# A change to a kernel

A Trainium2 kernel in Tile. Each change is traced through the code before it is run; then its result is given, and at the end why.

## The inputs

From the reference program:

~~~python
D_MODEL = 2048
BATCH = 1
SEQ = 256
DEPTH = 1
MIX_WIDTH = D_MODEL
ATTN_HEAD_DIM = 128
ATTN_WIDTH = MIX_WIDTH // 2
ATTN_HEADS = ATTN_WIDTH // ATTN_HEAD_DIM
MOBA_BLOCK = 256
MOBA_TOPK = 3
MOBA_QCHUNK = 32
REL_BUCKETS = 32
REL_MAX_DIST = 128
SSM_WIDTH = MIX_WIDTH - ATTN_WIDTH
SSM_HEAD_DIM = 64
SSM_HEADS = SSM_WIDTH // SSM_HEAD_DIM
SSM_GROUPS = 2
SSM_HEADS_PER_GROUP = SSM_HEADS // SSM_GROUPS
SSM_STATE = 128
SSM_CONV = 4
SSM_CHUNK = 128
SSM_CONV_CH = SSM_WIDTH + 2 * SSM_GROUPS * SSM_STATE
IN_COLS = 3 * ATTN_WIDTH + SSM_WIDTH + SSM_CONV_CH + SSM_HEADS
FFN_HIDDEN = 256 * (-(-8 * D_MODEL // (3 * 256)))
FFN_CONV = 3
NORM_EPS = 1e-6
NEG = -1e30
kernel_name = 'hybrid_moba_ssd_convffn'
_drawn_inputs = setup_inputs
def setup_inputs(seed: int = 0) -> dict:
    key = jax.random.key(seed)
    ks = jax.random.split(key, 18)
    f32 = jnp.float32
    def normal(k, shape, scale):
        return jax.random.normal(k, shape, f32) * scale
    def gain(k, width):
        return 1.0 + normal(k, (DEPTH, width), 0.02)
    x = normal(ks[0], (BATCH, SEQ, D_MODEL), 1.0)
    rel_bias = normal(ks[1], (REL_BUCKETS, ATTN_HEADS), 0.5)
    ln_mix_pre = gain(ks[2], D_MODEL)
    w_in = normal(ks[3], (DEPTH, D_MODEL, IN_COLS), D_MODEL ** -0.5)
    ssm_conv_w = normal(ks[4], (DEPTH, SSM_CONV, SSM_CONV_CH), SSM_CONV ** -0.5)
    ssm_conv_b = normal(ks[5], (DEPTH, SSM_CONV_CH), 0.02)
    dt0 = jnp.exp(jax.random.uniform(ks[6], (DEPTH, SSM_HEADS), f32, math.log(1e-3), math.log(1e-1)))
    dt_bias = dt0 + jnp.log(-jnp.expm1(-dt0))
    a_log = jnp.log(jax.random.uniform(ks[7], (DEPTH, SSM_HEADS), f32, 1.0, 16.0))
    d_skip = 1.0 + normal(ks[8], (DEPTH, SSM_HEADS), 0.1)
    ssm_norm_w = gain(ks[9], SSM_WIDTH)
    w_out = normal(ks[10], (DEPTH, MIX_WIDTH, D_MODEL), MIX_WIDTH ** -0.5)
    ln_mix_post = gain(ks[11], D_MODEL)
    ln_ffn_pre = gain(ks[12], D_MODEL)
    w_ffn_up = normal(ks[13], (DEPTH, D_MODEL, 2 * FFN_HIDDEN), D_MODEL ** -0.5)
    ffn_conv_w = normal(ks[14], (DEPTH, FFN_CONV, 2 * FFN_HIDDEN), FFN_CONV ** -0.5)
    ffn_conv_b = normal(ks[15], (DEPTH, 2 * FFN_HIDDEN), 0.02)
    w_ffn_down = normal(ks[16], (DEPTH, FFN_HIDDEN, D_MODEL), FFN_HIDDEN ** -0.5)
    ln_ffn_post = gain(ks[17], D_MODEL)
    return {'x': x, 'rel_bias': rel_bias, 'ln_mix_pre': ln_mix_pre, 'w_in': w_in,
            'ssm_conv_w': ssm_conv_w, 'ssm_conv_b': ssm_conv_b, 'dt_bias': dt_bias, 'a_log': a_log,
            'd_skip': d_skip, 'ssm_norm_w': ssm_norm_w, 'w_out': w_out, 'ln_mix_post': ln_mix_post,
            'ln_ffn_pre': ln_ffn_pre, 'w_ffn_up': w_ffn_up, 'ffn_conv_w': ffn_conv_w,
            'ffn_conv_b': ffn_conv_b, 'w_ffn_down': w_ffn_down, 'ln_ffn_post': ln_ffn_post}
def setup_inputs(seed=0):
    import zlib
    import numpy as np
    out = dict(_drawn_inputs(seed))
    spreads = {}
    factors = {'ssm_norm_w': 3.671,
     'ln_mix_post': 3.532,
     'ln_ffn_pre': 3.511,
     'ffn_conv_b': 3.477,
     'ln_ffn_post': 4.892}
    for name, (base, spread) in spreads.items():
        noise = np.random.default_rng([zlib.crc32(name.encode()), seed]).standard_normal(out[name].shape)
        drawn = base * np.exp(spread * noise) if base else spread * noise
        out[name] = jnp.asarray(drawn.astype(out[name].dtype))
    for name, factor in factors.items():
        out[name] = (out[name] * factor).astype(out[name].dtype)
    return out
~~~

## The kernel

This version passes the check below. Parts that the changes do not touch are left out, as marked.

~~~python
from contextlib import ExitStack
import numpy as np
import concourse.bass as bass
import concourse.tile as tile
from concourse import mybir
from concourse._compat import with_exitstack
F32 = mybir.dt.float32
F32R = mybir.dt.float32r
I32 = mybir.dt.int32
BF16 = mybir.dt.bfloat16
AF = mybir.ActivationFunctionType
ALU = mybir.AluOpType
AX = mybir.AxisListType
PSUM = bass.MemoryType.PSUM
DRAM = bass.MemoryType.DRAM
P = 128
D = 2048
S = 256
NT = S // P
KT = D // P
H = 8
SH = 16
SG = 2
FF = 5632
NF = FF // P
HALF = NF // 2
EPS = 1e-6
NEG = -1e30
QSCALE = 128.0 ** -0.5
UE = 1024
RELW = 384
RAWB = 4
SPLB = 4
WARM = 16
C3 = 88 + 24
PIECES = [(0, 256, 0), (1664, 2048, 1), (256, 640, 0), (640, 1152, 0), (1152, 1664, 0)]
V_MIXPOST, V_FFNPRE, V_FFNPOST, V_HEADS = 0, D, 2 * D, 3 * D
def f32(ap):
    return ap.bitcast(F32)
class Weights:
    def __init__(self, nc, pool, units):
        self.nc, self.pool, self.units = nc, pool, units
        self.fetched, self.ready, self.place = 0, [], {}
    def split(self, raw, hi, lo, i, s):
        nc = self.nc
        nc.sync.dma_start(out=raw[:, s], in_=self.units[i][:, s])
        nc.scalar.copy(hi[:, s], raw[:, s])
        nc.vector.tensor_tensor(lo[:, s], raw[:, s], f32(hi[:, s]), op=ALU.subtract)
    def tiles(self, i):
        raw = self.pool.tile([P, UE], F32, name="raw", tag="raw", bufs=RAWB)
        if i in self.place:
            hi, lo = self.place[i]
        else:
            hi, lo = (self.pool.tile([P, UE], F32R, name="w" + n, tag="w" + n, bufs=SPLB)
                      for n in ("hi", "lo"))
        self.ready.append((hi, lo))
        return raw, hi, lo, i
    def begin(self, n):
        self.fetched = n
        return [self.tiles(i) for i in range(n)]
    def fetch(self):
        while self.fetched < len(self.units):
            i = self.fetched
            self.fetched += 1
            self.split(*self.tiles(i), slice(0, UE))
            if i not in self.place:
                return
    def take(self):
        while not self.ready:
            self.fetch()
        return self.ready.pop(0)
@with_exitstack
def decoder_layer(ctx, tc, x, xT, win, wdt, wout, wup, wdown, relb, vec, cols, mconv, fconv,
                  consts, onehot, out):
    nc = tc.nc
    ctx.enter_context(nc.allow_non_contiguous_dma(reason="overlapping rows of the bias table"))
    pers = ctx.enter_context(tc.tile_pool(name="pers", bufs=1))
    wp = ctx.enter_context(tc.tile_pool(name="wp", bufs=1))
    acc = ctx.enter_context(tc.tile_pool(name="acc", bufs=4, space=PSUM))
    msc = ctx.enter_context(tc.tile_pool(name="msc", bufs=4, space=PSUM))
    aux = nc.gpsimd.dma_start
    def row_bcast(off, n):
        return bass.AP(tensor=vec.tensor, offset=vec.offset + off, ap=[[0, P], [1, n]])
    def psum(name):
        return msc.tile([P, 512], F32, name=name, tag="m")
    def tok(t):
        return slice(t * P, (t + 1) * P)
    def chunk(c):
        return slice(c * 512, (c + 1) * 512)
    def rsqrt(a, meanwhile=None):
        w = a.shape[-1]
        y, q, r = (pers.tile([P, w], F32, name="rs" + n, tag=f"rs{n}{w}", bufs=4) for n in "yqr")
        nc.gpsimd.tensor_tensor(y, a, mhalf[:, :w], op=ALU.pow)
        if meanwhile:
            meanwhile()
        if w == 1:
            nc.vector.scalar_tensor_tensor(q, y, a, y, op0=ALU.mult, op1=ALU.mult)
        else:
            nc.vector.tensor_tensor(q, y, y, op=ALU.mult)
            nc.vector.tensor_tensor(q, q, a, op=ALU.mult)
        nc.vector.tensor_scalar(q, q, -0.5, 1.5, op0=ALU.mult, op1=ALU.add)
        nc.vector.tensor_tensor(r, y, q, op=ALU.mult)
        return r
    def mean_rsqrt(src, inv):
        w = src.shape[-1]
        a = pers.tile([P, w], F32, name="rsa", tag=f"rsa{w}", bufs=4)
        nc.vector.tensor_scalar(a, src, inv, EPS, op0=ALU.mult, op1=ALU.add)
        return rsqrt(a)
    def early_sum(parts):
        a, b = (pers.tile([P, 1], F32, name="es" + n, tag="es" + n, bufs=2) for n in "ab")
        nc.vector.tensor_reduce(a, parts, axis=AX.X, op=ALU.add)
        nc.vector.tensor_scalar(b, a, 1.0 / D, EPS, op0=ALU.mult, op1=ALU.add)
        return b
    def late_rsqrt(part, early, meanwhile):
        a = pers.tile([P, 1], F32, name="rsa", tag="rsa1", bufs=4)
        nc.vector.tensor_scalar(a, part, 1.0 / D, early, op0=ALU.mult, op1=ALU.add)
        return rsqrt(a, meanwhile)
    def along_tokens(dst, rs):
        ps = psum("prb")
        for t in range(NT):
            nc.tensor.transpose(ps[:, tok(t)], rs[t].to_broadcast([P, P]), ident)
        nc.scalar.copy(dst, ps[:, :S])
    junk = pers.tile([P, 512], F32, name="junk")
    def square_sum(dst, src):
        nc.scalar.activation(junk, src, AF.Square, accum_out=dst)
    def split_evac(dst, k, ts, ps):
        hi, lo = dst[:, k, 0, ts], dst[:, k, 1, ts]
        nc.scalar.copy(hi, ps)
        nc.vector.tensor_tensor(lo, ps, f32(hi), op=ALU.subtract)
    def split_scaled(dst, k, ts, src, w):
        hi, lo = dst[:, k, 0, ts], dst[:, k, 1, ts]
        nc.scalar.activation(hi, src, AF.Copy, scale=w)
        nc.vector.scalar_tensor_tensor(lo, src, w, f32(hi), op0=ALU.mult, op1=ALU.subtract)
    def cols_part(ps, w, aT, k, j):
        s = tok(j)
        nc.tensor.matmul(ps, w[0][:, s], aT[:, k, :, :], start=(k == 0), stop=False)
        end[0] = nc.tensor.matmul(ps[:, :S], w[1][:, s], aT[:, k, 0, :], start=False,
                                  stop=(k == KT - 1)).ins
    def cols_tok(ps, w, aT, k, j, t):
        s = tok(j)
        both = ps.rearrange("p (b c) -> p b c", b=2)[:, :, tok(t)]
        nc.tensor.matmul(both, w[0][:, s], aT[:, k, :, tok(t)], start=(t == 0 and k == 0),
                         stop=False)
        if t == NT - 1:
            nc.tensor.matmul(ps[:, :S], w[1][:, s], aT[:, k, 0, :], start=False,
                             stop=(k == KT - 1))
    def cols_sum(dst, ps):
        nc.scalar.copy(dst, ps[:, S:])
        nc.vector.tensor_tensor(dst, ps[:, :S], dst, op=ALU.add)
    pending, end = [], [None]
    def defer(units, fn, *args):
        pending.append([units, fn, args])
    def tick():
        ws.fetch()
        for p in pending:
            p[0] -= 1
        due = [p for p in pending if p[0] <= 0]
        pending[:] = [p for p in pending if p[0] > 0]
        for _, fn, args in due:
            with tc.issue_after(end[0]):
                fn(*args)
    def cols_tile(ps, aT):
        for u in range(2):
            w = ws.take()
            for j in range(8):
                cols_part(ps, w, aT, u * 8 + j, j)
            tick()
    def cols_first(pss, aT, after):
        for k in range(KT):
            w = ws.take()
            for i, ps in enumerate(pss):
                cols_part(ps, w, aT, k, i)
            tick()
            after(k)
    def cols_pair(pss, aT):
        w = [[ws.take() for _ in pss] for _ in range(2)]
        for t in range(NT):
            for u in range(2):
                for j in range(8):
                    for i, ps in enumerate(pss):
                        cols_tok(ps, w[u][i], aT, u * 8 + j, j, t)
                if t == NT - 1:
                    for _ in pss:
                        tick()
    def col_psum():
        return acc.tile([P, 512], F32, name="pa", tag="a")
    def chunk_psums():
        return [acc.tile([P, 512], F32, name="pa", tag="a") for _ in range(NT)]
    def rows_part(ps, w, aT, k0, t, first, last):
        for j in range(2):
            s = chunk(j)
            a, b = aT[:, k0 + j, 0, tok(t)], aT[:, k0 + j, 1, tok(t)]
            nc.tensor.matmul(ps, a, w[0][:, s], start=(first and j == 0), stop=False)
            nc.tensor.matmul(ps, a, w[1][:, s], start=False, stop=False)
            end[0] = nc.tensor.matmul(ps, b, w[0][:, s], start=False,
                                      stop=(last and j == 1)).ins
    def rows_chunk(pss, aT, kts, first=True, last=True, done=None):
        n = len(kts)
        for i in range(n):
            w = ws.take()
            for t in range(NT):
                rows_part(pss[t], w, aT, kts[i], t, first and i == 0, last and i == n - 1)
            tick()
        if done:
            for t in range(NT):
                done(t, pss[t])
    def rows_staggered(pss, aT, kts, done, late, first=True):
        n = len(kts) - 8
        for i in range(n):
            w = ws.take()
            for t in range(NT):
                rows_part(pss[t], w, aT, kts[i], t, first and i == 0, False)
            tick()
        tail = [ws.take() for _ in range(8)]
        for t, order in ((0, range(8)), (1, (4, 5, 6, 7, 0, 1, 2, 3))):
            for o, j in enumerate(order):
                rows_part(pss[t], tail[j], aT, kts[n + j], t, first and n == 0 and o == 0, o == 7)
                if t == 1:
                    if j >= 4:
                        tick()
                    if o in late:
                        late[o]()
            done(t, pss[t])
    ws = Weights(nc, wp, [win[i] for i in range(win.shape[0])]
                 + [wout[i] for i in range(wout.shape[0])]
                 + [w for half in range(2)
                    for w in [wup[half * 88 + i] for i in range(88)]
                    + [wdown[half * 44 + i] for i in range(44)]])
    cstt = pers.tile([P, 2 * P + SH], F32, name="cst")
    ident, tri = (cstt[:, i * P:(i + 1) * P] for i in range(2))
    fold = cstt[:2 * SH, 2 * P:]
    ones = tri[:, P - 1:P]
    cw = pers.tile([P, 40], F32, name="cw")
    lnm, lnf, nw = cw[:, :KT], cw[:, KT:2 * KT], cw[:, 2 * KT:]
    mhalf = pers.tile([P, 2], F32, name="mhalf")
    nc.vector.memset(mhalf, -0.5)
    warm = pers.tile([P, 2], F32, name="warm")
    nc.scalar.activation(warm, mhalf, AF.Exp)
    rbc = pers.tile([P, S], F32, name="rbc", tag="rbc", bufs=1)
    zero = pers.tile([P, S], BF16, name="zero")
    nc.vector.memset(zero, 0.0)
    idle = psum("idle")
    for _ in range(WARM):
        nc.tensor.matmul(idle[:, :S], zero[:, :P], zero, start=True, stop=True)
    hT = pers.tile([P, KT, 2, S], F32R, name="hT", tag="h", bufs=1)
    with ExitStack() as mctx:
        mx = mctx.enter_context(tc.tile_pool(name="mx", bufs=1))
        mT = mx.tile([P, KT, 2, S], F32R, name="mT")
        with ExitStack() as actx:
            ax = actx.enter_context(tc.tile_pool(name="ax", bufs=1))
            dr = actx.enter_context(tc.tile_pool(name="dr", bufs=1, space=DRAM))
            xr = pers.tile([P, KT, S], F32, name="xr", tag="mm", bufs=1)
            nc.scalar.dma_start(out=cw, in_=cols)
            def load_x(g, n):
                nc.sync.dma_start(out=xr[:, g:g + n, :], in_=xT[:, g:g + n, :])
                for k in range(g, g + n):
                    split_scaled(hT, k, slice(0, S), xr[:, k, :], lnm[:, k:k + 1])
            wdr = ax.tile([P, KT, SH], F32, name="wdr")
            wd = ax.tile([P, KT, 2 * SH], F32R, name="wd")
            hv = ax.tile([P, 3, SH], F32, name="hv")
            mch = ax.tile([P, 12, 5], F32, name="mch")
            rb = ax.tile([33, H], F32, name="rb")
            oh = ax.tile([33, RELW], F32, name="oh", tag="rel", bufs=1)
            xsq = pers.tile([P, NT, D], F32, name="xsq", tag="xt", bufs=1)
            ssx = ax.tile([P, NT], F32, name="ssx")
            def load_small():
                nc.sync.dma_start(out=wdr, in_=wdt)
                nc.scalar.copy(wd[:, :, :SH], wdr)
                nc.vector.tensor_tensor(wd[:, :, SH:], wdr, f32(wd[:, :, :SH]), op=ALU.subtract)
                for dst, src in ((hv, row_bcast(V_HEADS, 48)), (mch, mconv), (cstt, consts),
                                 (rb, relb), (oh, onehot)):
                    nc.sync.dma_start(out=dst, in_=src)
                nc.vector.tensor_scalar(mch, mch, 0.5, None, op0=ALU.mult)
                nc.scalar.activation(aneg, hv[:, 1, :], AF.Exp)
                nc.vector.tensor_scalar(aneg, aneg, -1.0, None, op0=ALU.mult)
            def load_rows(t):
                nc.sync.dma_start(out=xsq[:, t, :], in_=x[0, tok(t), :])
                nc.scalar.activation(xsq[:, t, :], xsq[:, t, :], AF.Square,
                                     accum_out=ssx[:, t:t + 1])
            rr = ax.tile([P, NT], F32, name="rr")
            rh = ax.tile([P, NT], F32, name="rh")
            aneg = ax.tile([P, SH], F32, name="aneg")
            def token_rms():
                nc.vector.tensor_copy(rr, mean_rsqrt(ssx, 1.0 / D))
                nc.vector.tensor_scalar(rh, rr, 0.5, None, op0=ALU.mult)
# ... lines 286 to 295 left out
            def after(k):
                if k % 2 == 0 and k < 10:
                    load_x(6 + k, 2)
                elif k == 5:
                    load_small()
                elif k in (7, 9):
                    load_rows((k - 7) // 2)
                elif k == 13:
                    token_rms()
# ... lines 305 to 311 left out
            dsb = ax.tile([2 * SH, S], F32, name="dsb")
            nc.scalar.copy(dsb, pd)
            def small(name):
                return ax.tile([P, NT, SH], F32, name=name)
            dts, adt, acs, nacs = (small(n) for n in ("dts", "adt", "acs", "nacs"))
            dec, eacs = (ax.tile([P, SH], F32, name=n) for n in ("dec", "eacs"))
            rows = pers.tile([P, NT, SG, 8, P], F32, name="rows", tag="mm", bufs=1)
            acsT = ax.tile([2 * SH, NT, P], F32R, name="acsT")
            foldr = ax.tile([2 * SH, SH], F32R, name="foldr")
# ... lines 321 to 342 left out
            def decays():
                pc = psum("pc").rearrange("p (i c) -> p i c", c=SH)
                for t in range(NT):
                    nc.tensor.matmul(pc[:, t, :], tri, adt[:, t, :], start=True, stop=True)
                nc.tensor.matmul(pc[:, 2, :], ones.to_broadcast([P, P]), adt[:, 0, :], start=True,
                                 stop=True)
                nc.vector.tensor_copy(acs, pc[:, :NT, :])
                nc.vector.tensor_scalar(nacs, acs, -1.0, None, op0=ALU.mult)
                nc.vector.tensor_tensor(dec, pc[:, 2, :], acs[:, 0, :], op=ALU.subtract)
                nc.scalar.activation(dec, dec, AF.Exp)
                nc.scalar.activation(eacs, acs[:, 1, :], AF.Exp)
            def decay_rows():
                both = ax.tile([P, NT, 2, SH], F32R, name="both")
                hi, lo = both[:, :, 0, :], both[:, :, 1, :]
                nc.vector.tensor_copy(hi, acs)
                nc.vector.tensor_tensor(lo, acs, f32(hi), op=ALU.subtract)
                nc.vector.tensor_copy(foldr, fold)
                pat = psum("pat")
                for t in range(NT):
                    nc.tensor.transpose(pat[:2 * SH, tok(t)],
                                        f32(both[:, t, :, :].rearrange("p i h -> p (i h)")), ident)
                nc.vector.tensor_copy(acsT.rearrange("p t c -> p (t c)"), pat[:2 * SH, :S])
            def conv_mix(f, u, dst):
                wv = mch[:, f, :]
                c, th = (ax.tile([P, S], F32, name="cm" + n, tag="cv", bufs=5) for n in "ct")
                nc.vector.tensor_tensor(u, u, rbc, op=ALU.mult)
                nc.scalar.activation(c, u, AF.Identity, scale=wv[:, 3:4], bias=wv[:, 4:5])
                for sh in (1, 2, 3):
                    nc.vector.scalar_tensor_tensor(c[:, sh:], u[:, :S - sh], wv[:, 3 - sh:4 - sh],
                                                   c[:, sh:], op0=ALU.mult, op1=ALU.add)
                nc.scalar.activation(th, c, AF.Tanh)
                nc.vector.scalar_tensor_tensor(dst, th, 1.0, c, op0=ALU.add, op1=ALU.mult)
            bc = ax.tile([P, 4, S], F32, name="bc")
            xs = [ax.tile([P, 1024], F32, name=f"xs{t}") for t in range(NT)]
            btok = ax.tile([P, SG, P], F32, name="btok")
            cbT = ax.tile([P, NT, SG, P], F32, name="cbT")
            def b_and_c():
                pbt = psum("pbt").rearrange("p (g c) -> p g c", c=P)
                for g in range(SG):
                    nc.tensor.transpose(pbt[:, g, :], bc[:, g, :P], ident)
                nc.scalar.copy(btok, pbt[:, :SG, :])
                pcb = psum("pcb").rearrange("p (t g c) -> p t g c", t=NT, g=SG)
                for t in range(NT):
                    for g in range(SG):
                        nc.tensor.matmul(pcb[:, t, g, :], bc[:, g, tok(t)],
                                         bc[:, 2 + g, tok(t)], start=True, stop=True)
                mask = tri[:, None, None, :].to_broadcast([P, NT, SG, P])
                nc.vector.tensor_tensor(cbT, pcb, mask, op=ALU.mult)
            def x_tokens(f, xsT):
                px = psum("px")
                for t in range(NT):
                    nc.tensor.transpose(px[:, tok(t)], xsT[:, tok(t)], ident)
                for t in range(NT):
                    nc.scalar.copy(xs[t][:, tok(f)], px[:, tok(t)])
            def bias_rows():
                pr = psum("pr")
                nc.tensor.matmul(pr[:H, :RELW], rb, oh, start=True, stop=True)
                rv = ax.tile([H, RELW], F32, name="rv", tag="rel", bufs=1)
                nc.vector.tensor_copy(rv, pr[:H, :RELW])
                rd = dr.tile([H, RELW], F32, name="rd")
                aux(out=rd, in_=rv)
                aux(out=bias, in_=bass.AP(tensor=rd.tensor, offset=rd.offset,
                                          ap=[[1, P], [RELW, H], [1, S]]))
            bv = pers.tile([P, 2, D], F32, name="bv", tag="xt", bufs=1)
            bias = bv[:, 0, :].rearrange("p (h c) -> p h c", h=H)
            v = bv[:, 1, :].rearrange("p (t c) -> p t c", t=NT)
            def per_head(ap):
                return ap[:, :, None].to_broadcast([P, 8, 64])
            def heads(ap):
                return ap.rearrange("p (h d) -> p h d", d=64)
            prev = ax.tile([P, SG, 512], F32, name="prev")
# ... lines 414 to 430 left out
            def ssd_mask(g, i):
                for t in range(NT):
                    seg = rows[:, t, g, i:i + 2, :]
                    nc.vector.tensor_tensor(seg, seg,
                                            cbT[:, t, g, :][:, None, :].to_broadcast([P, 2, P]),
                                            op=ALU.mult)
            def ssd_inputs(t, g):
                hs = slice(g * 8, g * 8 + 8)
                xg = xs[t][:, chunk(g)]
                xc = ax.tile([P, 512], F32, name="xc", tag="xc", bufs=4)
# ... lines 441 to 443 left out
                if t == 0:
                    xd = ax.tile([P, 512], F32, name="xd", tag="xc", bufs=4)
# ... lines 446 to 448 left out
            def ssd_diag(t, g):
                xg = xs[t][:, chunk(g)]
                py = psum("py")
                for i in range(8):
                    nc.tensor.matmul(py[:, i * 64:(i + 1) * 64], rows[:, t, g, i, :],
                                     xcs[t, g][:, i * 64:(i + 1) * 64], start=True, stop=True)
                nc.vector.tensor_tensor(xg, xg, py, op=ALU.add)
                if t == 0:
                    pst = psum("pst")
                    nc.tensor.matmul(pst, btok[:, g, :], xcs[g], start=True, stop=True)
                    nc.scalar.copy(prev[:, g, :], pst)
            def ssd_off(g):
                xg = xs[1][:, chunk(g)]
                po = psum("po")
                nc.tensor.matmul(po, bc[:, 2 + g, tok(1)], prev[:, g, :], start=True, stop=True)
                yo = ax.tile([P, 512], F32, name="yo", tag="xc", bufs=4)
                nc.vector.tensor_tensor(heads(yo), heads(po),
                                        per_head(eacs[:, g * 8:g * 8 + 8]), op=ALU.mult)
                nc.vector.tensor_tensor(xg, xg, yo, op=ALU.add)
            xsTs = [ax.tile([P, S], F32, name="xsT", tag="xsT", bufs=4) for _ in range(4)]
# ... lines 469 to 490 left out
            def v_out(c):
                def fn(t, ps):
                    nc.scalar.activation(v[:, t, chunk(c)], ps, AF.Copy, scale=rr[:, t:t + 1])
                return fn
            for c in range(2):
                rows_chunk(chunk_psums(), hT, range(0, KT, 2), done=v_out(c))
            for f in range(4, 8):
                pa = col_psum()
                cols_tile(pa, hT)
                xsT = ax.tile([P, S], F32, name="xsT", tag="xsT", bufs=4)
# ... lines 501 to 508 left out
            def gate(c):
                def fn(t, ps):
                    sz = ax.tile([P, 512], F32, name="sz", tag="sz", bufs=2)
                    nc.scalar.activation(sz, ps, AF.Tanh, scale=rh[:, t:t + 1])
                    nc.vector.scalar_tensor_tensor(sz, sz, 1.0, ps, op0=ALU.add, op1=ALU.mult)
                    gate_norm(c, t, sz)
                return fn
            def gate_norm(c, t, sz):
                y = xs[t][:, chunk(c)]
                nc.vector.scalar_tensor_tensor(y, sz, rh[:, t:t + 1], y, op0=ALU.mult,
                                               op1=ALU.mult)
                sg = ax.tile([P, 1], F32, name="sg", tag="sg", bufs=2)
                square_sum(sg, y)
                rg = mean_rsqrt(sg, 1.0 / 512)
                nc.vector.tensor_scalar(y, y, rg, None, op0=ALU.mult)
                defer(3, gate_out, c, t)
            def gate_out(c, t):
                y = xs[t][:, chunk(c)]
                pt = psum("pyt").rearrange("p (j c) -> p j c", c=P)
                for j in range(4):
                    nc.tensor.transpose(pt[:, j, :], y[:, tok(j)], ident)
                for j in range(4):
                    k = c * 4 + j
                    split_scaled(mT, 8 + k, tok(t), pt[:, j, :], nw[:, k:k + 1])
            def logits(h, qT, kT):
# ... lines 534 to 536 left out
                pm = ax.tile([P, 3 * P], F32, name="pm", tag="pm", bufs=3)
# ... lines 538 to 540 left out
                st = ax.tile([P, 4], F32, name="st", tag="st", bufs=2)
# ... lines 542 to 552 left out
            def transposed(h, pm):
                pt = psum("ppt")
                for j, i in enumerate((0, 2, 1)):
                    nc.tensor.transpose(pt[:, tok(j)], pm[:, tok(i)], ident)
                pT = ax.tile([P, 3 * P], F32, name="pT", tag="pm", bufs=3)
                nc.scalar.copy(pT, pt[:, :3 * P])
                defer(1, values, h, pT)
            def values(h, pT):
                po = psum("pav")
                nc.tensor.matmul(po[:, :S], v[:, 0, tok(h)], pT[:, :S], start=True, stop=False)
                nc.tensor.matmul(po[:, :P], v[:, 1, tok(h)], pT[:, S:], start=False, stop=True)
                split_evac(mT, h, slice(0, S), po[:, S - 1::-1])
            def head(h):
                pq = col_psum()
                cols_tile(pq, hT)
                qT, kT = (ax.tile([P, S], F32, name=n, tag="qk", bufs=4) for n in ("qT", "kT"))
                cols_sum(kT, pq)
                nc.vector.scalar_tensor_tensor(qT, kT[:, ::-1], QSCALE, rbc[:, ::-1],
                                               op0=ALU.mult, op1=ALU.mult)
                pk = col_psum()
                cols_tile(pk, hT)
                cols_sum(kT, pk)
                nc.vector.tensor_tensor(kT, kT, rbc, op=ALU.mult)
                defer(2, logits, h, qT, kT)
            for h in range(2):
                head(h)
            for c in range(2):
                rows_chunk(chunk_psums(), hT, range(0, KT, 2), done=gate(c))
            for h in range(2, H):
                head(h)
            lo, hi = range(8, KT, 2), range(0, 8, 2)
            first = [chunk_psums() for _ in range(2)]
            for c in range(2):
                rows_chunk(first[c], mT, lo, last=False)
            assert not pending
        mm = pers.tile([P, NT, D], F32, name="mm", tag="mm", bufs=1)
        xt = pers.tile([P, NT, D], F32, name="xt", tag="xt", bufs=1)
        for t in range(NT):
            aux(out=xt[:, t, :], in_=x[0, tok(t), :])
        px = mctx.enter_context(tc.tile_pool(name="px", bufs=1))
        wpost = px.tile([P, D], F32, name="wpost")
        aux(out=wpost, in_=row_bcast(V_MIXPOST, D))
        lnrow = px.tile([P, D], F32, name="lnrow")
        aux(out=lnrow, in_=row_bcast(V_FFNPRE, D))
        own = [px.tile([P, 4, UE], F32R, name=f"own{c}") for c in "hl"]
        ws.place.update({C3 + i: (own[0][:, i, :], own[1][:, i, :]) for i in range(4)})
        ss = [[pers.tile([P, 4], F32, name=f"ss{n}{t}") for t in range(NT)] for n in range(3)]
        ss1 = pers.tile([P, NT, 4], F32, name="ss1")
        h2 = pers.tile([P, KT, 2, S], F32R, name="h2", tag="h", bufs=1)
        def post(c):
            def fn(t, ps):
                square_sum(ss[0][t][:, c:c + 1], ps)
                nc.vector.tensor_tensor(mm[:, t, chunk(c)], ps, wpost[:, chunk(c)], op=ALU.mult)
            return fn
        def last_post(t, ps):
            square_sum(ss[0][t][:, 3:4], ps)
            last = mm[:, t, chunk(3)]
            r = late_rsqrt(ss[0][t][:, 3:4], early[t], lambda: nc.vector.tensor_tensor(
                last, ps, wpost[:, chunk(3)], op=ALU.mult))
            if t == 1:
                for q in range(3):
                    hl = px.tile([P, 512], F32, name="hl", tag="hl", bufs=4)
                    nc.vector.scalar_tensor_tensor(hl, mwl[q], r, xl[q], op0=ALU.mult, op1=ALU.add)
                    features(t, q, hl)
            for q in ((0, 1, 2, 3), (3, 0, 1, 2))[t]:
                x1 = xt[:, t, chunk(q)]
                nc.vector.scalar_tensor_tensor(x1, mm[:, t, chunk(q)], r, x1, op0=ALU.mult,
                                               op1=ALU.add)
                if t == 0 or q == 3:
                    hl = px.tile([P, 512], F32, name="hl", tag="hl", bufs=4)
                    eng = nc.vector if t == 1 else nc.gpsimd
                    eng.tensor_tensor(hl, x1, lnrow[:, chunk(q)], op=ALU.mult)
                    hls.append(hl)
                    if t == 1:
                        features(t, q, hl)
            if t == 0:
                for q in range(3):
                    nc.gpsimd.tensor_tensor(xl[q], xt[:, 1, chunk(q)], xl[q], op=ALU.mult)
            else:
                second_rms()
        def weighted(q):
            nc.gpsimd.tensor_tensor(mwl[q], mm[:, 1, chunk(q)], lnrow[:, chunk(q)], op=ALU.mult)
        mwl = [wpost[:, chunk(q)] for q in range(3)]
        xl = [lnrow[:, chunk(q)] for q in range(3)]
        def features(t, q, hl):
            pt = psum("pxt").rearrange("p (j c) -> p j c", c=P)
            for j in range(4):
                nc.tensor.transpose(pt[:, j, :], hl[:, tok(j)], ident)
            split_evac(h2, slice(q * 4, q * 4 + 4), tok(t), pt)
        def second_rms():
            for t in range(NT):
                for q in range(4):
                    square_sum(ss1[:, t, q:q + 1], xt[:, t, chunk(q)])
            a = pers.tile([P, NT], F32, name="sum1")
            nc.vector.tensor_reduce(a, ss1, axis=AX.X, op=ALU.add)
            sums.append(mean_rsqrt(a, 1.0 / D))
        hls, sums = [], []
        for c in range(2):
            rows_chunk(first[c], mT, hi, first=False, done=post(c))
            weighted(c)
        both = list(lo) + list(hi)
        rows_chunk(chunk_psums(), mT, both, done=post(2))
        weighted(2)
        early = [early_sum(ss[0][t][:, :3]) for t in range(NT)]
        rows_staggered(chunk_psums(), mT, both, last_post,
                       {5: lambda: features(0, 0, hls[0]),
                        6: lambda: [features(0, q, hls[q]) for q in (1, 2)],
                        7: lambda: features(0, 3, hls[3])})
    fp = ctx.enter_context(tc.tile_pool(name="fp", bufs=1))
    fcv = fp.tile([P, 2 * NF, 4], F32, name="fcv")
    aux(out=fcv, in_=fconv)
    wpo = fp.tile([P, D], F32, name="wpo")
    aux(out=wpo, in_=row_bcast(V_FFNPOST, D))
    gT = fp.tile([P, HALF, 2, S], F32R, name="gT")
    fa = pers.tile([P, NT, D], F32, name="fa", tag="mm", bufs=1)
    rb2 = pers.tile([P, S], F32, name="rb2", tag="rbc", bufs=1)
    def conv_ffn(f, ps):
        wv = fcv[:, f, :]
        u, c = (fp.tile([P, S], F32, name="cf" + n, tag="cf", bufs=8) for n in "uc")
        cols_sum(u, ps)
        nc.vector.tensor_tensor(u, u, rb2, op=ALU.mult)
        nc.scalar.activation(c, u, AF.Identity, scale=wv[:, 2:3], bias=wv[:, 3:4])
        for sh in (1, 2):
            nc.vector.scalar_tensor_tensor(c[:, sh:], u[:, :S - sh], wv[:, 2 - sh:3 - sh],
                                           c[:, sh:], op0=ALU.mult, op1=ALU.add)
        return c
    fearly = []
    def fdone(half, c):
        def fn(t, ps):
            f = fa[:, t, chunk(c)]
            if half == 0:
                nc.scalar.copy(f, ps)
                return
            m = ps
            if c < 2:
                nc.vector.tensor_tensor(f, ps, f, op=ALU.add)
                m = f
            square_sum(ss[2][t][:, c:c + 1], m)
            def scale():
                nc.vector.tensor_tensor(f, m, wpo[:, chunk(c)], op=ALU.mult)
            if c < 3:
                scale()
                return
            r = late_rsqrt(ss[2][t][:, 3:4], fearly[t], scale)
            for i, (q, e, eng) in enumerate(PIECES):
                o, x1 = fa[:, t, q:e], xt[:, t, q:e]
                if eng:
                    nc.scalar.activation(o, o, AF.Copy, scale=r)
                    nc.gpsimd.tensor_tensor(x1, x1, o, op=ALU.add)
                else:
                    nc.vector.scalar_tensor_tensor(x1, o, r, x1, op0=ALU.mult, op1=ALU.add)
                (nc.sync if i % 2 else nc.scalar).dma_start(out=out[0, tok(t), q:e], in_=x1)
        return fn
    def gated(i, pg, pu):
        cg = conv_ffn(i, pg)
        nc.scalar.activation(cg, cg, AF.Gelu_apprx_tanh)
        cu = conv_ffn(NF + i, pu)
        k = i % HALF
        nc.vector.tensor_tensor(cu, cg, cu, op=ALU.mult)
        split_evac(gT, k, slice(0, S), cu)
    held = []
    for half in range(2):
        for i in range(half * HALF, (half + 1) * HALF):
            pg, pu = col_psum(), col_psum()
            if i == 0:
                cols_pair([pg, pu], h2)
                defer(2, lambda: along_tokens(rb2, [sums[0][:, t:t + 1] for t in range(NT)]))
                defer(2, gated, i, pg, pu)
            else:
                cols_tile(pg, h2)
                cols_tile(pu, h2)
                gated(i, pg, pu)
        if half == 1:
            own = pers.tile([P, 4, 2, UE], F32R, name="own", tag="h", bufs=1)
            n = len(ws.units) - 8
            ws.place.update({n + i: (own[:, i, 0, :], own[:, i, 1, :]) for i in range(4)})
        for c in range(4):
            if half == 0 and c >= 2:
                held.append([psum("ph") for _ in range(NT)])
                rows_chunk(held[-1], gT, range(0, HALF, 2), last=False)
            elif half == 1 and c == 2:
                rows_chunk(held[0], gT, range(0, HALF, 2), first=False, done=fdone(1, c))
            elif half == 1 and c == 3:
                fearly += [early_sum(ss[2][t][:, :3]) for t in range(NT)]
                rows_staggered(held[1], gT, range(0, HALF, 2), fdone(1, 3), {}, first=False)
            else:
                rows_chunk(chunk_psums(), gT, range(0, HALF, 2), done=fdone(half, c))
def _cols_units(w):
    k, n = w.shape
    a = w.reshape(k // 1024, 8, P, n // P, P)
    return np.ascontiguousarray(a.transpose(3, 0, 2, 1, 4)).reshape(-1, P, UE)
def _rows_units(w):
    k, n = w.shape
    a = w.reshape(k // 256, 2, P, n // 512, 512)
    return np.ascontiguousarray(a.transpose(3, 0, 2, 1, 4)).reshape(n // 512, k // 256, P, UE)
def _one_hot():
    n = np.arange(256)
    nf = np.maximum(n, 1).astype(np.float32)
    large = 16 + (np.log(nf / np.float32(16)) / np.float32(np.log(8.0)) * np.float32(16)).astype(np.int32)
    bucket = np.where(n < 16, n, np.minimum(large, 31))
    oh = np.zeros((33, RELW), np.float32)
    for m in range(RELW):
        d = 255 - m
        oh[bucket[d] if d >= 0 else 32, m] = 1.0
    return oh
def _constants():
    i = np.arange(P)
    c = np.zeros((P, 2 * P + SH), np.float32)
    c[i, i] = 1.0
    c[:, P:2 * P] = i[:, None] <= i[None, :]
    j = np.arange(2 * SH)
    c[j, 2 * P + j % SH] = 1.0
    return c
def kernel(**inputs):
    import concourse.bacc as bacc
    from concourse.bass_utils import run_bass_kernel_spmd
    a = {n: np.asarray(v) for n, v in inputs.items()}
    w_in, w_out, w_up, w_down = (a[n][0] for n in ("w_in", "w_out", "w_ffn_up", "w_ffn_down"))
    def cols(w):
        return _cols_units(w)
    def rows(w):
        return _rows_units(w).reshape(-1, P, UE)
    q, k = (cols(w_in[:, o:o + 1024]).reshape(H, 2, P, UE) for o in (0, 1024))
    first = np.concatenate([w_in[:, 5120:5632], w_in[:, 4096:4608]], axis=1)
    qk = np.stack([q, k], axis=1).reshape(H, -1, P, UE)
    win = np.concatenate([first.reshape(KT, P, UE), rows(w_in[:, 2048:3072]),
                          cols(w_in[:, 4608:5120]), qk[:2].reshape(-1, P, UE),
                          rows(w_in[:, 3072:4096]), qk[2:].reshape(-1, P, UE)])
    wdt = np.ascontiguousarray(w_in[:, 5632:].reshape(KT, P, SH).transpose(1, 0, 2))
    o = _rows_units(w_out)
    ssm, att = [4, 5, 6, 7], [0, 1, 2, 3]
    wout = np.concatenate([o[0, ssm], o[1, ssm], o[0, att], o[1, att],
                           o[2, ssm + att], o[3, ssm + att]])
    up = cols(w_up).reshape(2, NF, 2, P, UE)
    wup = np.ascontiguousarray(up.transpose(1, 0, 2, 3, 4)).reshape(-1, P, UE)
    wup[:4] = wup[[0, 2, 1, 3]]
    d = _rows_units(w_down).reshape(4, 2, HALF // 2, P, UE)
    wdown = np.ascontiguousarray(d.transpose(1, 0, 2, 3, 4)).reshape(-1, P, UE)
    def taps(w, b):
        t = np.concatenate([w[0], b], axis=0)
        return np.ascontiguousarray(t.reshape(t.shape[0], -1, P).transpose(2, 1, 0))
    f4 = np.float32
    arrays = {
        "x": a["x"],
        "xT": np.ascontiguousarray(a["x"][0].reshape(S, KT, P).transpose(2, 1, 0)),
        "win": win,
        "wdt": wdt,
        "wout": wout,
        "wup": wup,
        "wdown": wdown,
        "relb": np.concatenate([a["rel_bias"], np.full((1, H), NEG, f4)]),
# ... lines 804 to 811 left out
    }
    nc = bacc.Bacc("TRN2", target_bir_lowering=False, num_devices=1)
    args, feed = [], {}
    for name, arr in arrays.items():
        arr = np.ascontiguousarray(arr)
        feed[f"in_{name}_dram"] = arr
        args.append(nc.dram_tensor(f"in_{name}_dram", arr.shape, mybir.dt.from_np(arr.dtype),
                                   kind="ExternalInput").ap())
    args.append(nc.dram_tensor("out_0_dram", (1, S, D), F32, kind="ExternalOutput").ap())
    with tile.TileContext(nc) as tc:
        decoder_layer(tc, *args)
    r = run_bass_kernel_spmd(nc, [feed], core_ids=[0])
    return r.results[0]["out_0_dram"]
~~~

## The check

Each version is built for the chip and then run in the instruction-level simulator with its race detector on. The run must end, and the outputs must be finite and agree with the reference within bounds. A version can fail by a data race, a semaphore race, a deadlock, NaN or inf, wrong values, a read of memory that it has not written, or a refusal by the build. The simulator fills memory that was never written with NaN and refuses most reads of bytes that still belong to an earlier tile. Tile gives a tile its slot at its first write; tiles of one tag take their slots in the order in which the code first writes them, while other ready work may be reordered; a deadlock over slots is found when the kernel is built. The race detector takes semaphore waits and drains, with what follows from them, as order. Queue order serves between TensorE's matmuls and transposes, except in the row-tile case below; on another engine it does not order a compute instruction's write after an earlier compute instruction's read, whatever the distance. It also counts as data races, when nothing orders them, two engines on one PSUM bank and 32-partition quadrant, reads included; two matmuls from different row tiles of one tiling mode into one bank and quadrant; and two Pool instructions in which different Q7 cores both read or both write the same 16 partitions, the cores being counted from each operand's start partition. A wait on an engine's compute instruction covers its earlier compute instructions. Most reads of SBUF or PSUM bytes last written under another tensor's name are refused, padding included.

## Change 1, to the kernel above

~~~diff
--- before.py
+++ after.py
@@ -31,8 +31,9 @@
 RELW = 384
 RAWB = 4
 SPLB = 4
+HOLD = 7
+MORE = {"raw": 2, "whi": 3, "wlo": 3}
 WARM = 16
-C3 = 88 + 24
 PIECES = [(0, 256, 0), (1664, 2048, 1), (256, 640, 0), (640, 1152, 0), (1152, 1664, 0)]
 V_MIXPOST, V_FFNPRE, V_FFNPOST, V_HEADS = 0, D, 2 * D, 3 * D
 def f32(ap):
@@ -40,31 +41,37 @@
 class Weights:
     def __init__(self, nc, pool, units):
         self.nc, self.pool, self.units = nc, pool, units
-        self.fetched, self.ready, self.place = 0, [], {}
+        self.fetched, self.ready, self.more, self.base, self.behind = 0, [], None, 0, 0
+    def deepen(self, pool):
+        self.more, self.base, self.behind = pool, self.fetched, MORE["whi"]
     def split(self, raw, hi, lo, i, s):
         nc = self.nc
         nc.sync.dma_start(out=raw[:, s], in_=self.units[i][:, s])
         nc.scalar.copy(hi[:, s], raw[:, s])
         nc.vector.tensor_tensor(lo[:, s], raw[:, s], f32(hi[:, s]), op=ALU.subtract)
+    def place(self, i, n, bufs, dtype):
+        pool = self.pool
+        if self.more and (i - self.base) % (bufs + MORE[n]) < MORE[n]:
+            pool, bufs = self.more, MORE[n]
+        return pool.tile([P, UE], dtype, name=n, tag=n, bufs=bufs)
     def tiles(self, i):
-        raw = self.pool.tile([P, UE], F32, name="raw", tag="raw", bufs=RAWB)
-        if i in self.place:
-            hi, lo = self.place[i]
-        else:
-            hi, lo = (self.pool.tile([P, UE], F32R, name="w" + n, tag="w" + n, bufs=SPLB)
-                      for n in ("hi", "lo"))
+        raw = self.place(i, "raw", RAWB, F32)
+        hi, lo = (self.place(i, n, SPLB, F32R) for n in ("whi", "wlo"))
         self.ready.append((hi, lo))
         return raw, hi, lo, i
     def begin(self, n):
         self.fetched = n
         return [self.tiles(i) for i in range(n)]
     def fetch(self):
-        while self.fetched < len(self.units):
+        if self.fetched < len(self.units):
             i = self.fetched
             self.fetched += 1
             self.split(*self.tiles(i), slice(0, UE))
-            if i not in self.place:
-                return
+    def tick(self):
+        self.fetch()
+        if self.behind:
+            self.behind -= 1
+            self.fetch()
     def take(self):
         while not self.ready:
             self.fetch()
@@ -139,11 +146,12 @@
     def cols_tok(ps, w, aT, k, j, t):
         s = tok(j)
         both = ps.rearrange("p (b c) -> p b c", b=2)[:, :, tok(t)]
-        nc.tensor.matmul(both, w[0][:, s], aT[:, k, :, tok(t)], start=(t == 0 and k == 0),
-                         stop=False)
+        end[0] = nc.tensor.matmul(both, w[0][:, s], aT[:, k, :, tok(t)],
+                                  start=(t == 0 and k == 0), stop=False).ins
         if t == NT - 1:
-            nc.tensor.matmul(ps[:, :S], w[1][:, s], aT[:, k, 0, :], start=False,
-                             stop=(k == KT - 1))
+            end[0] = nc.tensor.matmul(ps[:, :S], w[1][:, s], aT[:, k, 0, :], start=False,
+                                      stop=(k == KT - 1)).ins
+        return end[0]
     def cols_sum(dst, ps):
         nc.scalar.copy(dst, ps[:, S:])
         nc.vector.tensor_tensor(dst, ps[:, :S], dst, op=ALU.add)
@@ -151,7 +159,7 @@
     def defer(units, fn, *args):
         pending.append([units, fn, args])
     def tick():
-        ws.fetch()
+        ws.tick()
         for p in pending:
             p[0] -= 1
         due = [p for p in pending if p[0] <= 0]
@@ -172,16 +180,20 @@
                 cols_part(ps, w, aT, k, i)
             tick()
             after(k)
-    def cols_pair(pss, aT):
-        w = [[ws.take() for _ in pss] for _ in range(2)]
-        for t in range(NT):
-            for u in range(2):
-                for j in range(8):
-                    for i, ps in enumerate(pss):
-                        cols_tok(ps, w[u][i], aT, u * 8 + j, j, t)
-                if t == NT - 1:
-                    for _ in pss:
-                        tick()
+    def cols_held(pss, aT):
+        w = []
+        def first():
+            w.extend(ws.take() for _ in range(2 * len(pss)))
+            for k in range(KT):
+                for i, ps in enumerate(pss):
+                    yield cols_tok(ps, w[k // 8 * len(pss) + i], aT, k, k % 8, 0)
+        def second(q):
+            for i, ps in enumerate(pss):
+                for k in range(q * 4, q * 4 + 4):
+                    cols_tok(ps, w[k // 8 * len(pss) + i], aT, k, k % 8, 1)
+                if q % 2:
+                    tick()
+        return first, second
     def col_psum():
         return acc.tile([P, 512], F32, name="pa", tag="a")
     def chunk_psums():
@@ -205,21 +217,20 @@
             for t in range(NT):
                 done(t, pss[t])
     def rows_staggered(pss, aT, kts, done, late, first=True):
-        n = len(kts) - 8
+        n = len(kts) - HOLD
         for i in range(n):
             w = ws.take()
             for t in range(NT):
                 rows_part(pss[t], w, aT, kts[i], t, first and i == 0, False)
             tick()
-        tail = [ws.take() for _ in range(8)]
-        for t, order in ((0, range(8)), (1, (4, 5, 6, 7, 0, 1, 2, 3))):
-            for o, j in enumerate(order):
-                rows_part(pss[t], tail[j], aT, kts[n + j], t, first and n == 0 and o == 0, o == 7)
+        tail = [ws.take() for _ in range(HOLD)]
+        for t in range(NT):
+            for j in range(HOLD):
+                rows_part(pss[t], tail[j], aT, kts[n + j], t, first and n + j == 0, j == HOLD - 1)
                 if t == 1:
-                    if j >= 4:
-                        tick()
-                    if o in late:
-                        late[o]()
+                    tick()
+                    if j in late:
+                        late[j]()
             done(t, pss[t])
     ws = Weights(nc, wp, [win[i] for i in range(win.shape[0])]
                  + [wout[i] for i in range(wout.shape[0])]
@@ -589,13 +600,12 @@
         xt = pers.tile([P, NT, D], F32, name="xt", tag="xt", bufs=1)
         for t in range(NT):
             aux(out=xt[:, t, :], in_=x[0, tok(t), :])
+        ws.deepen(ctx.enter_context(tc.tile_pool(name="wq", bufs=1, side="right")))
         px = mctx.enter_context(tc.tile_pool(name="px", bufs=1))
         wpost = px.tile([P, D], F32, name="wpost")
         aux(out=wpost, in_=row_bcast(V_MIXPOST, D))
         lnrow = px.tile([P, D], F32, name="lnrow")
         aux(out=lnrow, in_=row_bcast(V_FFNPRE, D))
-        own = [px.tile([P, 4, UE], F32R, name=f"own{c}") for c in "hl"]
-        ws.place.update({C3 + i: (own[0][:, i, :], own[1][:, i, :]) for i in range(4)})
         ss = [[pers.tile([P, 4], F32, name=f"ss{n}{t}") for t in range(NT)] for n in range(3)]
         ss1 = pers.tile([P, NT, 4], F32, name="ss1")
         h2 = pers.tile([P, KT, 2, S], F32R, name="h2", tag="h", bufs=1)
@@ -609,35 +619,17 @@
             last = mm[:, t, chunk(3)]
             r = late_rsqrt(ss[0][t][:, 3:4], early[t], lambda: nc.vector.tensor_tensor(
                 last, ps, wpost[:, chunk(3)], op=ALU.mult))
-            if t == 1:
-                for q in range(3):
-                    hl = px.tile([P, 512], F32, name="hl", tag="hl", bufs=4)
-                    nc.vector.scalar_tensor_tensor(hl, mwl[q], r, xl[q], op0=ALU.mult, op1=ALU.add)
-                    features(t, q, hl)
-            for q in ((0, 1, 2, 3), (3, 0, 1, 2))[t]:
+            for q in range(4):
                 x1 = xt[:, t, chunk(q)]
                 nc.vector.scalar_tensor_tensor(x1, mm[:, t, chunk(q)], r, x1, op0=ALU.mult,
                                                op1=ALU.add)
-                if t == 0 or q == 3:
-                    hl = px.tile([P, 512], F32, name="hl", tag="hl", bufs=4)
-                    eng = nc.vector if t == 1 else nc.gpsimd
-                    eng.tensor_tensor(hl, x1, lnrow[:, chunk(q)], op=ALU.mult)
-                    hls.append(hl)
-                    if t == 1:
-                        features(t, q, hl)
-            if t == 0:
-                for q in range(3):
-                    nc.gpsimd.tensor_tensor(xl[q], xt[:, 1, chunk(q)], xl[q], op=ALU.mult)
-            else:
-                second_rms()
-        def weighted(q):
-            nc.gpsimd.tensor_tensor(mwl[q], mm[:, 1, chunk(q)], lnrow[:, chunk(q)], op=ALU.mult)
-        mwl = [wpost[:, chunk(q)] for q in range(3)]
-        xl = [lnrow[:, chunk(q)] for q in range(3)]
-        def features(t, q, hl):
+                hl = px.tile([P, 512], F32, name="hl", tag="hl", bufs=4)
+                nc.vector.tensor_tensor(hl, x1, lnrow[:, chunk(q)], op=ALU.mult)
+                hls.append(hl)
+        def features(t, q):
             pt = psum("pxt").rearrange("p (j c) -> p j c", c=P)
             for j in range(4):
-                nc.tensor.transpose(pt[:, j, :], hl[:, tok(j)], ident)
+                nc.tensor.transpose(pt[:, j, :], hls[t * 4 + q][:, tok(j)], ident)
             split_evac(h2, slice(q * 4, q * 4 + 4), tok(t), pt)
         def second_rms():
             for t in range(NT):
@@ -645,24 +637,37 @@
                     square_sum(ss1[:, t, q:q + 1], xt[:, t, chunk(q)])
             a = pers.tile([P, NT], F32, name="sum1")
             nc.vector.tensor_reduce(a, ss1, axis=AX.X, op=ALU.add)
-            sums.append(mean_rsqrt(a, 1.0 / D))
-        hls, sums = [], []
+            return mean_rsqrt(a, 1.0 / D)
+        hls = []
         for c in range(2):
             rows_chunk(first[c], mT, hi, first=False, done=post(c))
-            weighted(c)
         both = list(lo) + list(hi)
         rows_chunk(chunk_psums(), mT, both, done=post(2))
-        weighted(2)
         early = [early_sum(ss[0][t][:, :3]) for t in range(NT)]
-        rows_staggered(chunk_psums(), mT, both, last_post,
-                       {5: lambda: features(0, 0, hls[0]),
-                        6: lambda: [features(0, q, hls[q]) for q in (1, 2)],
-                        7: lambda: features(0, 3, hls[3])})
+        def done(t, ps):
+            if t == 0:
+                last_post(t, ps)
+        begun = [col_psum() for _ in range(2)]
+        pss = chunk_psums()
+        rows_staggered(pss, mT, both, done, {HOLD - 4 + q: lambda q=q: features(0, q) for q in range(4)})
+        begun += [psum("pq") for _ in range(2)]
+        held_first, held_second = cols_held(begun, h2)
+        marks = list(held_first())
+        with tc.high_priority():
+            last_post(1, pss[1])
+            for q, mark in ((0, marks[48]), (1, marks[63])):
+                with tc.issue_after(mark):
+                    features(1, q)
+        for q in range(4):
+            held_second(q)
+            if q < 2:
+                with tc.high_priority():
+                    with tc.issue_after(end[0]):
+                        features(1, q + 2)
+        sums = second_rms()
     fp = ctx.enter_context(tc.tile_pool(name="fp", bufs=1))
     fcv = fp.tile([P, 2 * NF, 4], F32, name="fcv")
     aux(out=fcv, in_=fconv)
-    wpo = fp.tile([P, D], F32, name="wpo")
-    aux(out=wpo, in_=row_bcast(V_FFNPOST, D))
     gT = fp.tile([P, HALF, 2, S], F32R, name="gT")
     fa = pers.tile([P, NT, D], F32, name="fa", tag="mm", bufs=1)
     rb2 = pers.tile([P, S], F32, name="rb2", tag="rbc", bufs=1)
@@ -712,20 +717,18 @@
         split_evac(gT, k, slice(0, S), cu)
     held = []
     for half in range(2):
-        for i in range(half * HALF, (half + 1) * HALF):
+        if half == 0:
+            along_tokens(rb2, [sums[:, t:t + 1] for t in range(NT)])
+            for i in range(2):
+                defer(1 + 2 * i, gated, i, *begun[2 * i:2 * i + 2])
+        for i in range(max(2, half * HALF), (half + 1) * HALF):
             pg, pu = col_psum(), col_psum()
-            if i == 0:
-                cols_pair([pg, pu], h2)
-                defer(2, lambda: along_tokens(rb2, [sums[0][:, t:t + 1] for t in range(NT)]))
-                defer(2, gated, i, pg, pu)
-            else:
-                cols_tile(pg, h2)
-                cols_tile(pu, h2)
-                gated(i, pg, pu)
+            cols_tile(pg, h2)
+            cols_tile(pu, h2)
+            gated(i, pg, pu)
         if half == 1:
-            own = pers.tile([P, 4, 2, UE], F32R, name="own", tag="h", bufs=1)
-            n = len(ws.units) - 8
-            ws.place.update({n + i: (own[:, i, 0, :], own[:, i, 1, :]) for i in range(4)})
+            wpo = pers.tile([P, D], F32, name="wpo", tag="h", bufs=1)
+            aux(out=wpo, in_=row_bcast(V_FFNPOST, D))
         for c in range(4):
             if half == 0 and c >= 2:
                 held.append([psum("ph") for _ in range(NT)])
@@ -785,7 +788,7 @@
                            o[2, ssm + att], o[3, ssm + att]])
     up = cols(w_up).reshape(2, NF, 2, P, UE)
     wup = np.ascontiguousarray(up.transpose(1, 0, 2, 3, 4)).reshape(-1, P, UE)
-    wup[:4] = wup[[0, 2, 1, 3]]
+    wup[:8] = wup[[0, 2, 4, 6, 1, 3, 5, 7]]
     d = _rows_units(w_down).reshape(4, 2, HALF // 2, P, UE)
     wdown = np.ascontiguousarray(d.transpose(1, 0, 2, 3, 4)).reshape(-1, P, UE)
     def taps(w, b):
~~~

### Trace

**Step 1. The hunks in order.**
- Constants: `HOLD = 7`, `MORE = {"raw": 2, "whi": 3, "wlo": 3}`; `C3` goes.
- `Weights`: `place` becomes a method. After `deepen`, units alternate between pool `wp` (raw 4, whi 4, wlo 4) and a new pool (2, 3, 3). `tick` fetches one extra unit for three ticks.
- `cols_tok` returns its last matmul and sets `end[0]`.
- `cols_pair` becomes `cols_held`, in two passes over tokens.
- `rows_staggered` holds 7 units instead of 8, in plain order.
- Pool `wq` opens on the right side; `own` (32 KiB) leaves `px`.
- `last_post` makes all four `hl` per token tile on Vector; `features(t, q)` reads `hls`.
- The end of the mixer begins four FFN column tiles: two in `acc`, two in `msc`.
- `wpo` moves to `pers` tag "h". The first two gated pairs are deferred. `wup[:8]` is permuted.

**Step 2. Slots per tag after `deepen`.** `place` tests `(i - self.base) % (bufs + MORE[n]) < MORE[n]`. For "whi" the period is 4 + 3 = 7. Residues 0, 1, 2 go to `wq` (3 slots) and residues 3 to 6 go to `wp` (4 slots). Any seven consecutive units fill exactly the seven slots, and unit i+7 falls in the same pool as unit i. For raw the period is 6, and raw is read only by the split, so it frees early. Nothing in this kernel opens another place for hi, since the dictionary of owned places is gone.

**Step 3. Does `rows_staggered` fit?** `tail = [ws.take() for _ in range(HOLD)]` holds 7 hi and 7 lo. In the mixer `len(kts)` = 8, so n = 1: unit 0 is used by both token tiles and then released, and seven are held. Token tile 0 runs over all seven, then token tile 1 releases them in order j = 0..6. Seven live units meet seven slots, so this closes. For the last FFN chunk `len(kts)` = 11 and n = 4, with the same hold.

The start flag is `first and n + j == 0`. With n = 1 the start comes from the first loop (`first and i == 0`), and the stop comes at j = 6. These are right.

**Step 4. `hl` and `features(0, q)`.** `done(0)` calls `last_post(0)`, which appends four `hl` tiles. During t = 1, j = 3..6 call `features(0, 0..3)`, which read `hls[0..3]`. `last_post(1)` appends the next four, taking the four "hl" slots after those reads in code order. The indices `t * 4 + q` match. Closed.

**Step 5. PSUM slots.** `pss` takes two "a" slots. The two `begun` tiles from `col_psum` are first written in `held_first`, later than `pss`, and the post(2) pair is released by its own evacuation. The two "pq" tiles take two of four "m" slots, leaving two for "pxt". No shortage arises here.

**Step 6. Weight order for the held tiles.** The original order is pair 0 gate (kh 0, 1), pair 0 up (0, 1), pair 1 gate, pair 1 up. The permutation `[0, 2, 4, 6, 1, 3, 5, 7]` puts the four first halves first. `w[k // 8 * len(pss) + i]` with four tiles reads units 0..3 for k < 8 and 4..7 for k ≥ 8. The order agrees with `begun` and with `gated(i, *begun[2 * i:2 * i + 2])`.

**Step 7. How many units does `cols_held` hold?** `w.extend(ws.take() for _ in range(2 * len(pss)))` with four tiles takes 8. The first pass runs k = 0..15, each over i = 0..3, with t = 0:
- k = 0: matmuls read hi of units 0, 1, 2, 3 (marks 0..3).
- k = 8: hi of units 4, 5, 6, 7 (marks 32..35). Mark 35 is the first to need unit 7.
- k = 15: marks 60..63; mark 63 reads hi of unit 7.

Can any of units 0..6 be released before unit 7 is written? The second pass reads `w[0][:, s]` again for each k with t = 1. Units 0..3 are read for k = 0..7, that is in `held_second(0)` and `held_second(1)`. Units 4..7 are read in `held_second(2)` and `held_second(3)`. So every hi tile lives until at least `held_second(1)`.

Unit 7's hi is in the same pool as unit 0's, and all slots of that pool are held by units among 0..6 of this group. It can be first written only after one of them is released.

**Step 8. Could reordering break the wait?** Could the scheduler run the second pass of tile 0 early, since tile 0 itself needs only units 0 and 4? Releasing unit 0 needs `held_second(1)` for i = 0, k = 4..7, which reads `h2[:, 4:8, :, tok(1)]`. Those columns are written by `features(1, 1)`, issued under `for q, mark in ((0, marks[48]), (1, marks[63]))` with `tc.issue_after(mark)`. Its transposes are TensorE instructions, so each gets an edge from mark 63.

Mark 63 is k = 15, i = 3, and reads hi of unit 7. The same holds for units 1, 2 and 3: their last reads also have k up to 7 and so need `features(1, 1)`. Units 4..6 need the later features, which follow in turn.

The loop is therefore: hi of unit 7 waits for a slot; the slot waits for `held_second(1)`; that waits for `features(1, 1)`; that waits for mark 63; that reads hi of unit 7. `tc.high_priority()` changes only which ready instruction goes first, and none of these is ready.

**Step 9. Does the base or the earlier depth loosen the count?** `deepen` runs before the second half of the first two output chunks and before chunks 2 and 3, more than 20 units before the held FFN units. All eight are past `base`, in the seven-slot regime. `behind` only fetches earlier and adds no slot. The first pass leaves lo unread, but lo has its own tag and does not free hi.

**Step 10. Space, as a refusal could come first.** `wq` is 2 × 4 + 3 × 4 + 3 × 4 = 32 KiB, and `own` gave back 32 KiB of `px`. In the FFN phase `fp` holds about 44 KiB of `gT`, 8 KiB of "cf" and 1.4 KiB of `fcv`. With `wq` that is under the mixer phase's `mT` 32, `wq` 32, `px` 24. `wpo` is 8 KiB in the 32 KiB "h" slot. No refusal is seen.

**Step 11. Other places.** `wpo` is loaded when half == 1, before `fdone(1, c)` reads it, after `h2`'s last use. `sums` is one [P, 2] tile, sliced per t. These close.

**Step 12. Weighing.** The one fault found is the eighth held unit against seven hi slots, tied shut by the edge from mark 63. It holds on every schedule, and it is met when slots are assigned, so the build is expected to report a deadlock before any value exists.

Verdict before the run: it deadlocks (chance of passing: 4 in 100).

### Result

The version deadlocked.

~~~text
DeadlockException: Deadlock detected!
Tile wpo_9407 (needed by I-9408, InstDMACopy from kernel.py::731) is waiting for a slot of tag 'h' of pool 'pers' (bufs=1); all of that tag's slots are held by h2_3082.
Tile whi_3613 (needed by I-3616, InstTensorCopy from kernel.py::50) is waiting for a slot of tag 'whi' (without tag= or offset=, a tile's tag is its name) of pool 'wp' (bufs=4); all of that tag's slots are held by whi_3505, whi_3560, whi_3579, whi_3598.
Tile whi_3767 (needed by I-3770, InstTensorCopy from kernel.py::50) is waiting for a slot of tag 'whi' (without tag= or offset=, a tile's tag is its name) of pool 'wq' (bufs=3); all of that tag's slots are held by whi_3517, whi_3529, whi_3541.
Tile raw_3961 (needed by I-3964, InstDMACopy from kernel.py::49) is waiting for a slot of tag 'raw' (without tag= or offset=, a tile's tag is its name) of pool 'wq' (bufs=2); all of that tag's slots are held by raw_3794, raw_3808.
Tile raw_3875 (needed by I-3878, InstDMACopy from kernel.py::49) is waiting for a slot of tag 'raw' (without tag= or offset=, a tile's tag is its name) of pool 'wp' (bufs=4); all of that tag's slots are held by raw_3612, raw_3766, raw_3780, raw_3861.
If the tiles on a line above must be live at the same time, raise bufs= for their tag or give some of them another tag.
  line 824, in kernel: with tile.TileContext(nc) as tc:
~~~

## Trying a fix

Step 7 found this fault: `whi_3767`, barred from `wq` with its 3 slots held, fits the eighth held unit; step 8 closes its loop. The `wpo`, `wp` and raw lines follow from it. An eighth hi slot is needed; one raw slot can pay for it.

~~~diff
--- before.py
+++ after.py
@@ -33,5 +33,5 @@
 SPLB = 4
 HOLD = 7
-MORE = {"raw": 2, "whi": 3, "wlo": 3}
+MORE = {"raw": 1, "whi": 4, "wlo": 3}
 WARM = 16
 PIECES = [(0, 256, 0), (1664, 2048, 1), (256, 640, 0), (640, 1152, 0), (1152, 1664, 0)]
~~~

Eight hi slots let mark 63 run, so `features(1, 1)` and `held_second(1)` can follow. Seven lo slots suffice: only the second pass reads lo, and unit 0 frees its lo before unit 7's is needed in `held_second(2)`. `wq` stays at 4 + 16 + 12 = 32 KiB. Five raw slots and a fourth extra fetch only change waiting. A later fault, hidden by the deadlock, remains the main risk. Chance of passing: 82 in 100.

The patched version passed the check.

The run confirms that one more hi slot cures the deadlock; the patched version was not run on a chip. It leaves every `tc.issue_after` as it was and gives up one raw slot, six becoming five, which no run tested alone. The cause names the wrong tile: "`whi_3767` ... fits the eighth held unit". That is `whi_3613`, waiting in `wp`: of the two waiting hi tiles it has the lower number, next above those of the seven held. So the `wp` line is the fault itself, and the `wq` line, of a later unit, follows from it. Ordering `features(1, 1)` after a mark below 35 is another place, not tried.

## Why change 1 failed

A tile waits for its first write while all slots of its tag in its pool are held, as the message states; the edge from mark 63 comes from the code. Before the change, `cols_pair` took four units with `SPLB = 4` slots, and `features` for the second token tile came before it, under no edge from its matmuls, so nothing that had to free a slot waited for a further unit.

On a chip. The build stops while the instructions are being ordered, so no program exists and nothing reaches a chip.

The trace in hindsight. Steps 7 and 8 decided it, and both hold. The message bears out the end of step 7: the waiting hi tile is in the same pool as the first of the seven held, `wp`. The result settles the doubt of step 8, that reordering or priority might release a slot early, and shows that space did not refuse first. The `wpo` wait is on `h2`, whose last readers come after the stalled matmuls, so it does not contradict step 11. The patched version, with eight hi slots and still seven lo slots, agrees with step 9 that lo has its own tag, and with the 32 KiB of step 10, which it keeps.

To carry over. When a change holds a group of tiles across two passes and orders the data of the second pass after the end of the first, count the tiles of each tag that the first pass reads against that tag's slots, pool by pool.
